# A change to a kernel

A Trainium2 kernel in raw Bass for eight cores. Each change is traced through the code before it is run; then its result is given, and at the end why.

## The inputs

From the reference program:

~~~python
D_MODEL = 1024
BATCH = 16
SEQ = 2048
DEPTH = 2
SSD_WIDTH = D_MODEL
SSD_HEAD_DIM = 64
SSD_HEADS = SSD_WIDTH // SSD_HEAD_DIM
SSD_GROUPS = 2
SSD_STATE = 128
SSD_CONV = 4
SSD_CHUNK = 128
SSD_CONV_DIM = SSD_WIDTH + 2 * SSD_GROUPS * SSD_STATE
ATTN_HEAD_DIM = 64
ATTN_WIDTH = D_MODEL // 2
ATTN_Q_HEADS = ATTN_WIDTH // ATTN_HEAD_DIM
ATTN_KV_HEADS = 2
WINDOW = 128
CONF_WIDTH = D_MODEL // 2
CONF_KERNEL = 31
MIX_WIDTH = SSD_WIDTH + ATTN_WIDTH + CONF_WIDTH
IN_SPLITS = (MIX_WIDTH, SSD_CONV_DIM, SSD_HEADS, ATTN_Q_HEADS * ATTN_HEAD_DIM,
             ATTN_KV_HEADS * ATTN_HEAD_DIM, ATTN_KV_HEADS * ATTN_HEAD_DIM, 2 * CONF_WIDTH)
D_IN_PROJ = sum(IN_SPLITS)
EPS = 1e-5
def setup_inputs(seed: int = 0) -> dict:
    key = jax.random.key(seed)
    ks = jax.random.split(key, 20)
    f32 = jnp.float32
    nrm = lambda k, s, sc: jax.random.normal(k, s, f32) * sc
    x = jax.random.normal(ks[0], (BATCH, SEQ, D_MODEL), f32)
    norm_w = 1.0 + nrm(ks[1], (DEPTH, D_MODEL), 0.02)
    w_in = nrm(ks[2], (DEPTH, D_MODEL, D_IN_PROJ), D_MODEL ** -0.5)
    ssd_conv_w = nrm(ks[3], (DEPTH, SSD_CONV, SSD_CONV_DIM), SSD_CONV ** -0.5)
    ssd_conv_b = nrm(ks[4], (DEPTH, SSD_CONV_DIM), 0.02)
    dt0 = jnp.exp(jax.random.uniform(ks[5], (DEPTH, SSD_HEADS), f32,
                                     math.log(1e-3), math.log(1e-1)))
    ssd_dt_bias = dt0 + jnp.log(-jnp.expm1(-dt0))
    ssd_a_log = jnp.log(jax.random.uniform(ks[6], (DEPTH, SSD_HEADS), f32, 1.0, 16.0))
    ssd_d = 1.0 + nrm(ks[7], (DEPTH, SSD_HEADS), 0.1)
    ssd_norm_w = 1.0 + nrm(ks[8], (DEPTH, SSD_WIDTH), 0.02)
    attn_sinks = nrm(ks[9], (DEPTH, ATTN_Q_HEADS), 1.0)
    conf_dw_w = nrm(ks[10], (DEPTH, CONF_KERNEL, CONF_WIDTH), CONF_KERNEL ** -0.5)
    conf_dw_b = nrm(ks[11], (DEPTH, CONF_WIDTH), 0.02)
    conf_ln_w = 1.0 + nrm(ks[12], (DEPTH, CONF_WIDTH), 0.02)
    conf_ln_b = nrm(ks[13], (DEPTH, CONF_WIDTH), 0.02)
    w_out = nrm(ks[14], (DEPTH, MIX_WIDTH, D_MODEL), MIX_WIDTH ** -0.5)
    final_norm_w = 1.0 + nrm(ks[15], (D_MODEL,), 0.02)
    return {"x": x, "norm_w": norm_w, "w_in": w_in, "ssd_conv_w": ssd_conv_w,
            "ssd_conv_b": ssd_conv_b, "ssd_dt_bias": ssd_dt_bias, "ssd_a_log": ssd_a_log,
            "ssd_d": ssd_d, "ssd_norm_w": ssd_norm_w, "attn_sinks": attn_sinks,
            "conf_dw_w": conf_dw_w, "conf_dw_b": conf_dw_b, "conf_ln_w": conf_ln_w,
            "conf_ln_b": conf_ln_b, "w_out": w_out, "final_norm_w": final_norm_w}
~~~

## The kernel

This version passes the check below. Parts that the changes do not touch are left out, as marked.

~~~python
from contextlib import ExitStack
import numpy as np
import concourse.bass as bass
import concourse.mybir as mybir
from concourse.bass_utils import run_bass_kernel_spmd
F32 = mybir.dt.float32
BF16 = mybir.dt.bfloat16
AF = mybir.ActivationFunctionType
ALU = mybir.AluOpType
D_MODEL = 1024
SEQ = 2048
BATCH = 16
NCORES = 8
T = 512
NCH = 4
NSLOT = 22
SLOT = 4096
EPS = 1e-5
# ... lines 19 to 21 left out
FILL_S = [
    [["o0"], ["o1"], ["q0"], ["o2"], ["o3"], ["q1"]],
    [["o4"], ["o5"], ["q2"], ["cg0"], ["ca0"], ["yt0", "q3", "cg1"]],
    [["o6"], ["o7"], ["ca1", "cg2"], ["ca2"], ["cg3"], ["yt1", "ca3"]],
    [["zc0"], ["zc1"], ["zc2"], ["zc3"], ["za0"], ["yt2", "za1", "za2", "za3"]],
]
PRE_A = ["ht0", "ht1", "ht2", "ht3"]
FILL_A = [
    ["z0", "v0", "v1", "x0", "x1", "x2", "cv0", "k0", "c0", "x3", "c1", "pt0", "x4", "pt1", "yt3", "c2"],
    ["x5", "pv0", "cv1", "c3", "x6", "cv2", "c4", "pt2", "x7", "c5", "pt3", "x8", "cv3", "c6"],
    ["x9", "pv1", "z1", "c7", "z2", "c8", "pt4", "c9", "pt5", "lr0", "z3", "z4"],
    ["x10", "pv2", "x11", "c10", "z5", "c11", "pt6", "ct0", "ct1", "z6", "pt7", "ct2", "ct3", "z7", "pv3"],
]
FIRST_A = [
    ["v0", "v1", "k0", "x0", "x1", "x2", "c0", "x3", "c1", "x4", "c2"],
    ["x5", "c3", "x6", "c4", "x7", "c5"],
# ... lines 38 to 44 stand in the diff
PER = dict(
    h=4, hT=4, kT=2, v1=2, dtr=2, dt=7, dte=2, xin=12, xh=12, xt=12, xbcT=12, gz=8, kzh=1, vh=1, qT=4, gza=4, gzc=4,
    sig=4, cin=4, Dh=1, cvt=4, bn=8, lnl=1, lnr=1, nmr=1, cn=4, csl=4, yTc=4, R=2, lrs=9, s1=4, xs=4, Btm=4, ea=4,
    xdt=4, cbm=4, lt=8, LT=8, xdd=8, M=8, yop=4, yo=4, ydp=4, yb=12, stp=4, S=4, Sd=4, Sbf=4, xsD=4, gs=8, gsl=4, gsr=4,
    ys=8, yT=4, sc=16, mm=8, ngm=16, pex=32, es=8, den=16, psc=32, ptc=8, oT=4, xres=8, ssq=4, ssl=2,
    rstd=2, fsq=4, fsl=2, frs=2, fx=4,
)
EVICT = {"o": "xres", "za": "gza", "zc": "gzc", "cg": "sig", "ca": "cin", "q": "qT", "cv": "cvt", "yt": "yT", "ht": "hT",
         "k": "kT", "v": "dtr", "x": "xin", "c": "xbcT", "ct": "csl", "z": "gz", "pt": "ptc", "pv": "oT",
         "lr": "lrs"}
# ... lines 55 to 63 stand in the diff
        return ["kv"]
    if k == "x":
        return ["X%d" % (i // 4)]
    if k == "c":
        return ["D%d" % (i // 6)]
    if k == "z":
        return ["Z%d" % (i // 4)]
    return [k] if k in ("q", "za", "zc", "cg", "ca") else []
def cols_of(b):
    return 3072 if b[0] == "D" else 2048 if b == "M4" else SLOT
def used(ap, b):
    return V(ap, [[512, 8], [1, 272]]) if b == "kv" else ap[:, 0:cols_of(b)]
# ... lines 76 to 84 stand in the diff
        self.layers = list(layers)
        nc = self.nc = bass.Bass("TRN2", target_bir_lowering=False)
        ntok = n_sc * T
        L = nlayers_total
        dt_ = nc.dram_tensor
        self.x_d = dt_("x", [ntok, D_MODEL], F32, kind="ExternalInput").ap()
        self.wpack = dt_("wpack", [L, NSLOT, 128, SLOT], F32, kind="ExternalInput").ap()
        self.pvec = dt_("pvec", [L, 128, 44], F32, kind="ExternalInput").ap()
        self.bvec = dt_("bvec", [L, 64], F32, kind="ExternalInput").ap()
        self.cbias = dt_("cbias", [L, 128, 512], F32, kind="ExternalInput").ap()
        self.fnw_d = dt_("fnw", [1, D_MODEL], F32, kind="ExternalInput").ap()
        self.taps_d = dt_("taps", [128, 656], F32, kind="ExternalInput").ap()
        self.cmat_d = dt_("cmat", [128, 1176], F32, kind="ExternalInput").ap()
        self.y_d = dt_("y", [ntok, D_MODEL], F32, kind="ExternalOutput").ap()
        self.wbf = dt_("wbf", [L, NSLOT, 128, SLOT], BF16).ap()
        self.xmid = [dt_("xmid%d" % l, [ntok, D_MODEL], F32).ap() for l in range(L)]
        self.steps = [(sc, l) for l in self.layers for sc in range(n_sc)]
        self.N = len(self.steps)
        self._plan()
        self._alloc()
    def _plan(self):
        self.gaps, self.units = {}, []
        for n in range(-1, self.N):
            if n >= 0:
                for j in range(NCH):
                    for p in range(6):
# ... lines 111 to 124 stand in the diff
                    self.where[(u.dn, b)] = len(self.loads)
                    self.loads.append((u.dn, b))
                    self.first_unit.append(u.idx)
                self.last_unit[self.where[(u.dn, b)]] = u.idx
        self.slot_of, self.follows, self.freed, held = [], [], {}, [None] * NR
        for g in range(len(self.loads)):
            s = min(range(NR), key=lambda i: -1 if held[i] is None else self.last_unit[held[i]])
            self.slot_of.append(s)
            self.follows.append(held[s])
            if held[s] is not None:
# ... lines 135 to 137 left out
        self.casts0 = ["wa", "wb", "wc", "wd"]
        self.landed, count = [], {}
        for g in range(len(self.loads)):
            name = ("rca%d" if g in self.first else "rld%d") % self.slot_of[g]
            count[name] = count.get(name, 0) + 16
# ... lines 143 to 145 left out
        self.xluse = [("n", 0, j) for j in range(2)]
        for n in range(self.N):
            if n + 1 < self.N:
# ... lines 149 to 167 stand in the diff
    def ends(self, n):
        return self.steps[n][0] % (SEQ // T) == SEQ // T - 1 or self.steps[n][0] == self.n_sc - 1
# ... lines 170 to 173 left out
    def _alloc(self):
# ... lines 175 to 182 left out
        self.fnw = sb("fnwb", [128, D_MODEL], F32)
# ... lines 184 to 188 left out
        self.xr_all = sb("xr", [128, 4, 512], F32)
        self.xr = [self.xr_all[:, i, :] for i in range(4)]
        self.ss = sb("ss", [128, 8], F32)
        self.fs = sb("fs", [128, 8], F32)
        self.junk = sb("junk", [128, 1024], BF16)
        self.h01 = sb("h01", [128, 2, 1024], BF16)
        self.hT = sb("hT", [128, 8, T], BF16)
# ... lines 196 to 216 left out
        self.Sst = sb("S", [128, 1024], F32)
# ... lines 218 to 239 left out
        self.aH, self.aL, self.aS, self.aR = [self.xs_tm[:, 256 * i:256 * i + 256] for i in range(4)]
        self.stage = self.ybuf
# ... lines 242 to 247 stand in the diff
        self.Mst = [V(self.gza, [[1, 2048]]), V(self.gzc, [[1, 2048]]), V(self.cin, [[1, 2048]]), V(xr, [[1, 2048]]),
                    V(xr, [[1, 2048]], 2048), V(self.Pm, [[1, 2048]]), V(self.h01, [[1, 2048]]), V(xl[0], [[1, 2048]]),
                    V(xl[1], [[1, 2048]])]
    def _sems(self, stack):
        names = list(PER) + ["fu", "cst", "ini", "bvi", "cbi", "bld"]
# ... lines 253 to 259 stand in the diff
    def wait_ge(self, e, name, value):
        key = (id(e), name)
        if value > self.seen.get(key, 0):
            e.wait_ge(self.sem[name], value)
            self.seen[key] = value
    def then_inc(self, inst, name, by=1):
        inst.then_inc(self.sem[name], by)
    def at(self, name, n, k):
        return n * PER[name] + k
    def unit_done(self, e, name, dn):
        self.wait_ge(e, "fu", self.of[(name, dn)].idx + 1)
    def evicted(self, e, u):
        if u.kind == "v":
            self.wait_ge(e, "v1", self.at("v1", u.dn, u.i + 1))
        per = 2 if u.kind in ("k", "lr") else 1
        self.wait_ge(e, EVICT[u.kind], self.at(EVICT[u.kind], u.dn, per * (u.i + 1)))
# ... lines 276 to 278 left out
    def xrow(self, e, dn, j):
        if dn == 0 and j >= 2:
            self.wait_ge(e, "x0%d" % j, 16)
# ... lines 282 to 285 left out
    def kept(self, e, l, b):
        if l == self.layers[0]:
            self.wait_ge(e, "wc%d_%d" % (l, WBLK[b]), 32 if b in ("M0", "M1", "M2", "M3") else 16)
# ... lines 289 to 291 left out
    def ring_free(self, e, g):
        f = self.follows[g]
        if f is not None:
# ... lines 295 to 301 left out
    def xsrc(self, n):
        l = self.layers.index(self.steps[n][1])
        return self.x_d if l == 0 else self.xmid[l - 1]
    def rows(self, t, n, j):
        sc = self.steps[n][0]
# ... lines 307 to 313 stand in the diff
                sp.dma_start(out=used(self.wbf[l0, WBLK[b]], b), in_=used(self.ring[self.slot_of[g]], b)).then_inc(
                    self.sem["wc%d_%d" % (l0, WBLK[b])], 16)
        for g in self.freed.get(u.idx, []):
            if g not in self.first:
# ... lines 318 to 322 left out
                sp.dma_start(out=used(self.ring[s], b), in_=used(self.wbf[l, WBLK[b]], b)).then_inc(self.sem["rld%d" % s], 16)
        if u.kind == "x" and dn == 0 and 1 <= u.i <= 9:
            self.sp_M(sp, u.i - 1)
        if u.name in ("x10", "x11") and dn == 0:
            i = u.i - 10
            self.wait_ge(sp, "bld", i + 1)
            sp.dma_start(out=self.wbf[l0, WBLK["D%d" % i]][:, 0:3072], in_=self.D0[i]).then_inc(
# ... lines 330 to 345 stand in the diff
            m = n - self.n_sc
            for half in halves:
                r = m * 8 + half * 4 + j
                self.wait_ge(sp, "xst%d" % (r % 4), 16 * (r // 4 + 1))
    def sp_xr(self, sp, n, k):
        if not 0 <= n < self.N:
            return
        half, j = divmod(k, 4)
        r = n * 8 + k
        if n == 0:
            self.kept(sp, self.layers[0], "M1")
            self.kept(sp, self.layers[0], "M2")
        self.sp_mid(sp, n, j, [half])
# ... lines 359 to 364 stand in the diff
        if i >= 2:
            k2, n2, j2 = self.xluse[i - 2]
            if k2 == "n":
                self.wait_ge(sp, "h", self.at("h", n2, j2 + 1))
            else:
                self.wait_ge(sp, "fy%d" % (i % 2), 16 * self.fy_count(i - 2))
        if kind == "n":
            if n == 1:
                self.kept(sp, self.layers[0], "M3")
                self.kept(sp, self.layers[0], "M4")
            self.sp_mid(sp, n, j, [0, 1])
            src = self.xsrc(n)
        else:
            for half in range(2):
                r = n * 8 + half * 4 + j
                self.wait_ge(sp, "xst%d" % (r % 4), 16 * (r // 4 + 1))
            src = self.xmid[-1]
        sp.dma_start(out=self.xl[i % 2], in_=self.rows(src, n, j)).then_inc(self.sem["xl%d" % (i % 2)], 16)
    def fy_count(self, i):
        return sum(1 for k in range(i % 2, i + 1, 2) if self.xluse[k][0] == "f")
    def sp_rel(self, sp, n):
        self.wait_ge(sp, "cin", self.at("cin", n, 4))
        self.wait_ge(sp, "Dh", self.at("Dh", n, 0))
        for gg in range(4):
            for p in range(4):
                sp.dma_start(out=V(self.Dt[p * 32:(p + 1) * 32, gg, 8:9], [[4 * 136, 4], [1, 128]]),
                             in_=V(self.cin[gg * 32:(gg + 1) * 32, 0, p * 128:p * 128 + 1], [[T, 4], [1, 128]])).then_inc(
                                 self.sem["rel"], 16)
    def sp_M(self, sp, k):
        l0, b = self.layers[0], 13 + k // 2
        self.wait_ge(sp, "bld", 3 + k)
        sp.dma_start(out=self.wbf[l0, b][:, (k % 2) * 2048:(k % 2 + 1) * 2048], in_=self.Mst[k]).then_inc(
            self.sem["wc%d_%d" % (l0, b)], 16)
    def sp_program(self, sp):
        for j in range(2):
            self.sp_xl(sp, ("n", 0, j))
        sp.dma_start(out=self.stage, in_=self.cmat_d[:, 0:1024]).then_inc(self.sem["dcm"], 16)
        for j in range(2, 4):
            sp.dma_start(out=self.x0[j - 2], in_=self.rows(self.x_d, 0, j)).then_inc(self.sem["x0%d" % j], 16)
        for l in self.layers:
            sp.dma_start(out=self.pv[l], in_=self.pvec[l]).then_inc(self.sem["dpv%d" % l], 16)
        sp.dma_start(out=self.taps, in_=self.taps_d).then_inc(self.sem["dtap"], 16)
        for l in self.layers:
            sp.dma_start(out=self.bv[l], in_=self.bvec[l:l + 1, :].partition_broadcast(128)).then_inc(self.sem["dbv%d" % l], 16)
        sp.dma_start(out=self.stage2[:, 0:144], in_=self.cmat_d[:, 1024:1168]).then_inc(self.sem["dnm"], 16)
        sp.dma_start(out=self.scl, in_=self.cmat_d[:, 1168:1176]).then_inc(self.sem["dscl"], 16)
# ... lines 411 to 417 stand in the diff
                    for u in self.gaps.get((n, "S", j, p), []):
                        self.sp_unit(sp, u)
            for a in range(-1, NCH):
                for u in self.gaps.get((n, "A", a, 0), []):
# ... lines 422 to 428 stand in the diff
        if self.step > 0 and self.later:
            l, b, q = self.later.pop(0)
            rows = slice(32 * q, 32 * q + 32)
            pool.dma_start(out=self.wbf[l, WBLK[b]][rows], in_=self.wpack[l, WBLK[b]][rows]).then_inc(
                self.sem[self.group[(l, b)][0]], 16)
    def pool_first(self, pool, now):
        l0 = self.layers[0]
        while self.due and self.due[0][0] <= now:
# ... lines 437 to 439 left out
            pool.dma_start(out=used(self.ring[self.slot_of[g]], b), in_=used(self.wpack[l0, WBLK[b]], b)).then_inc(
                self.sem["rca%d" % self.slot_of[g]], 16)
# ... lines 442 to 448 left out
    def pool_store(self, pool, n, k):
        if not 0 <= n < self.N:
            return
        half, j = divmod(k, 4)
        r = n * 8 + k
        l = self.layers.index(self.steps[n][1])
        self.wait_ge(pool, "xres", self.at("xres", n, k + 1))
        pool.dma_start(out=self.rows(self.xmid[l], n, j)[:, half * 512:(half + 1) * 512], in_=self.xr[r % 4]).then_inc(
            self.sem["xst%d" % (r % 4)], 16)
    def pool_y(self, pool, m, j):
        i = self.xlidx[("f", m, j)]
        self.wait_ge(pool, "fx", self.at("fx", self.fin_no(m), j + 1))
        pool.dma_start(out=self.rows(self.y_d, m, j), in_=self.xl[i % 2]).then_inc(self.sem["fy%d" % (i % 2)], 16)
# ... lines 462 to 477 left out
    def pool_S(self, pool, n, j):
# ... lines 479 to 485 left out
        self.then_inc(pool.tensor_tensor(out=S3, in0=S3, in1=cdb, op=ALU.mult), "Sd")
# ... lines 487 to 496 left out
    def pool_A(self, pool, n):
        dn = n + 1
# ... lines 499 to 512 left out
        for a in range(NCH):
            for u in self.gaps[(n, "A", a, 0)]:
                if u.kind == "x":
# ... lines 516 to 518 left out
                if n < 0:
                    self.due += [(u.idx + 8, g) for g in self.freed.get(u.idx, []) if g in self.first]
                    self.pool_first(pool, u.idx)
            if n >= 0 and a == 1:
                self.unit_done(pool, "cv3", n)
                if self.ends(n):
                    self.then_inc(pool.memset(self.Dt[:, :, 0:8], 0.0), "Dh")
# ... lines 526 to 532 stand in the diff
            for p in range(2):
                self.pool_R(pool, dn, p)
        if n < 0:
            self.pool_first(pool, len(self.units))
    def pool_program(self, pool):
# ... lines 538 to 541 left out
        self.due = [(0, g) for g in sorted(self.first) if self.follows[g] is None]
        self.pool_first(pool, 0)
        self.wait_ge(pool, "ini", 8)
        for n in range(-1, self.N):
            self.step = n
            if n >= 0:
                for l in {self.steps[n][1]}:
                    self.wait_ge(pool, "dbv%d" % l, 16)
                for j in range(NCH):
                    self.pool_S(pool, n, j)
                    if n == 0:
                        b = self.casts0[j]
                        pool.dma_start(out=self.wbf[l0, WBLK[b]], in_=self.wpack[l0, WBLK[b]]).then_inc(
                            self.sem["wc%d_%d" % (l0, WBLK[b])], 16)
                    self.pool_cast(pool)
            if n + 1 < self.N and self.steps[n + 1][1] != l0:
                while self.later:
                    self.pool_cast(pool)
# ... lines 560 to 569 stand in the diff
            k, i, dn, bank = u.kind, u.i, u.dn, u.bank
# ... lines 571 to 577 stand in the diff
                self.wait_ge(pe, "oT", self.at("oT", dn, j + 1))
                for q in range(2):
                    w3 = V(self.wslot(pe, dn, "wabcd"[0] + "abcd"[2 * half + q]), [[512, 8], [1, 512]])
# ... lines 581 to 583 left out
            elif k in ("q", "zc", "cg", "ca", "za", "x", "k"):
                b = {"x": "X%d" % (i // 4), "k": "kv"}.get(k, k)
                s3 = V(self.wslot(pe, dn, b), [[512, 8], [1, 512]])
                self.wait_ge(pe, "hT", self.at("hT", dn, 4))
                c0 = (i % 4) * 128
                for kc in range(8):
                    m = pe.matmul(ps[:, bank, :], lhsT=s3[:, kc, c0:c0 + 128], rhs=hT[:, kc, :], start=(kc == 0), stop=(kc == 7))
            elif k == "z":
                s3 = V(self.wslot(pe, dn, "Z%d" % (i // 4)), [[512, 8], [1, 512]])
                j = i % 4
                self.wait_ge(pe, "hT", self.at("hT", dn, j + 1))
# ... lines 595 to 597 left out
            elif k == "v":
                s3 = V(self.wslot(pe, dn, "kv"), [[512, 8], [1, 512]])
                self.wait_ge(pe, "hT", self.at("hT", dn, 2 * i + 2))
# ... lines 601 to 617 left out
            elif k == "cv":
                l = self.steps[dn][1]
                self.wait_ge(pe, "cbi", 5 * (self.layers.index(l) + 1))
                self.wait_ge(pe, "rel", 256 * (dn + 1))
# ... lines 622 to 658 left out
            elif k == "yt":
# ... lines 660 to 662 left out
            elif k == "ht":
# ... lines 664 to 667 left out
    def pe_program(self, pe):
        ps, psb, xbcT = self.ps, self.psb, self.xbcT
        self.wait_ge(pe, "cst", 3)
        for n in range(-1, self.N):
            if n >= 0:
                for j in range(NCH):
                    self.pe_S(pe, n, j)
# ... lines 675 to 681 stand in the diff
        self.wait_ge(pe, "xbcT", self.at("xbcT", n, 12))
        self.wait_ge(pe, "dt", self.at("dt", n, 7))
# ... lines 684 to 698 left out
        for hh in range(2):
            if hh:
                self.wait_ge(pe, "LT", self.at("LT", n, 2 * j + 1))
            elif j:
                self.wait_ge(pe, "S", self.at("S", n, j))
# ... lines 704 to 737 left out
    def pe_A(self, pe, n, a):
        ps = self.ps
        if n >= 0:
# ... lines 741 to 747 left out
            for b in range(4):
                if b == 2:
                    self.wait_ge(pe, "S", self.at("S", n, 4))
# ... lines 751 to 754 left out
        self.pe_units(pe, self.gaps[(n, "A", a, 0)])
    def act_units(self, act, us):
# ... lines 757 to 762 stand in the diff
            self.wait_ge(act, "fu", u.idx + 1)
            if k == "q":
                self.wait_ge(act, "sc", self.at("sc", dn, 0))
                o = act.copy(self.qT[:, i, :], pb)
            elif k == "za":
                self.wait_ge(act, "oT", self.at("oT", dn, 0))
                self.kept(act, self.layers[0], "M0")
                o = act.activation(out=self.gza[:, i, :], in_=pb, func=AF.Silu)
            elif k == "zc":
                self.wait_ge(act, "yTc", self.at("yTc", dn, 0))
                self.kept(act, self.layers[0], "M0")
                o = act.activation(out=self.gzc[:, i, :], in_=pb, func=AF.Silu)
            elif k == "cg":
                self.wait_ge(act, "cin", self.at("cin", dn, i))
                self.wait_ge(act, "cbi", 5 * len(self.layers))
                o = act.activation(out=self.sig, in_=pb, func=AF.Tanh, scale=0.5)
# ... lines 779 to 783 left out
            elif k == "ct":
                self.wait_ge(act, "yTc", self.at("yTc", dn, max(i - 1, 0)))
                o = act.activation(out=self.csl[:, i % 2, :], in_=self.psb[:, u.bank, 0:T], func=AF.Silu,
                                   scale=pv[:, 36 + i:37 + i], bias=pv[:, 40 + i:41 + i])
            elif k == "k":
# ... lines 789 to 791 left out
                self.then_inc(act.copy(kz[0:64, 0, 128:640], pb[0:64, :]), "kT")
# ... lines 793 to 801 left out
    def act_norm(self, act, dn, pr):
        ss = self.ss
        for j in (2 * pr, 2 * pr + 1):
# ... lines 805 to 808 left out
            self.then_inc(act.activation(out=self.junk, in_=x, func=AF.Square, accum_out=ss[:, j:j + 1]), "ssq")
        sl = slice(4 + 2 * pr, 6 + 2 * pr)
        self.wait_ge(act, "ssq", self.at("ssq", dn, 2 * pr + 2))
        self.then_inc(act.activation(out=ss[:, sl], in_=ss[:, 2 * pr:2 * pr + 2], func=AF.Ln, scale=1.0 / D_MODEL, bias=EPS), "ssl")
        self.wait_ge(act, "ssl", self.at("ssl", dn, pr + 1))
        self.then_inc(act.activation(out=ss[:, sl], in_=ss[:, sl], func=AF.Exp, scale=-0.5), "rstd")
    def act_fin(self, act, m, pr):
        fs, k = self.fs, self.fin_no(m)
        for j in (2 * pr, 2 * pr + 1):
            i = self.xlidx[("f", m, j)]
            self.wait_ge(act, "xl%d" % (i % 2), 16 * (i // 2 + 1))
            self.wait_ge(act, "fx", self.at("fx", k - 1, j + 1))
            self.wait_junk(act)
            self.njunk("fsq", self.at("fsq", k, j + 1))
            self.then_inc(act.activation(out=self.junk, in_=self.xl[i % 2], func=AF.Square, accum_out=fs[:, j:j + 1]), "fsq")
        sl = slice(4 + 2 * pr, 6 + 2 * pr)
        self.wait_ge(act, "fsq", self.at("fsq", k, 2 * pr + 2))
# ... lines 826 to 831 stand in the diff
    def njunk(self, name, value):
        self.junk_last = (name, value)
    def act_gs(self, act, n, j):
# ... lines 835 to 837 left out
        for g in range(2):
            self.then_inc(act.activation(out=self.junk[:, g * 512:(g + 1) * 512], in_=self.ybuf[:, g * 512:(g + 1) * 512],
                                         func=AF.Square, accum_out=self.gss[:, g:g + 1]), "gs")
        self.njunk("gs", self.at("gs", n, 2 * j + 2))
        self.wait_ge(act, "gs", self.at("gs", n, 2 * j + 2))
        self.then_inc(act.activation(out=self.gss[:, 2:4], in_=self.gss[:, 0:2], func=AF.Ln, scale=1.0 / 512, bias=EPS), "gsl")
        self.wait_ge(act, "gsl", self.at("gsl", n, j + 1))
        self.then_inc(act.activation(out=self.gss[:, 2:4], in_=self.gss[:, 2:4], func=AF.Exp, scale=-0.5), "gsr")
    def act_Sbf(self, act, n, j):
        self.wait_ge(act, "S", self.at("S", n, j + 1))
        self.wait_ge(act, "yop", self.at("yop", n, j + 1))
        self.then_inc(act.copy(self.Sbf, self.Sst), "Sbf")
    def act_S(self, act, n, j):
# ... lines 851 to 862 left out
        self.then_inc(act.activation(out=self.ea, in_=ps[:, 6, 384:416], func=AF.Exp), "ea")
# ... lines 864 to 875 left out
        for p in range(2 if j < 2 else 0, 6):
            if (j, p) in ((1, 5), (2, 5)) and n + 1 < self.N:
                self.act_norm(act, n + 1, j - 1)
            self.act_units(act, self.gaps[(n, "S", j, p)])
    def act_A(self, act, n, a):
        ps, sm = self.ps, self.sm
        dn = n + 1
        if a == 1 and dn < self.N:
            dts = self.dts
            self.wait_ge(act, "dt", self.at("dt", dn, 3))
            self.then_inc(act.activation(out=dts[:, 3, :], in_=dts[:, 2, :], func=AF.Exp), "dte")
            self.wait_ge(act, "dte", self.at("dte", dn, 1))
            self.then_inc(act.activation(out=dts[:, 3, :], in_=dts[:, 3, :], func=AF.Ln, bias=1.0), "dte")
# ... lines 889 to 895 stand in the diff
                self.wait_ge(act, "cn", self.at("cn", n, 0))
                self.then_inc(act.activation(out=self.rs4[:, 4:8], in_=self.rs4[:, 0:4], func=AF.Exp, scale=-0.5), "lnr")
            for hf in range(2):
                self.wait_ge(act, "ngm", self.at("ngm", n, 4 * a + 2 * hf + 1))
                if a:
                    self.unit_done(act, "pt%d" % (2 * a - 2 + hf), n)
                if n + 1 < self.N:
                    self.unit_done(act, "ht3", n + 1)
                self.kept(act, self.layers[0], "M2")
                for hd in range(4 * hf, 4 * hf + 4):
                    b, g = divmod(hd, 2)
                    self.then_inc(act.activation(out=self.Pm[:, hd, :], in_=ps[:, self.SCB[b], g * 256:(g + 1) * 256], func=AF.Exp,
                                                 scale=0.125, bias=sm[:, 1, hd:hd + 1], accum_out=sm[:, 2, hd:hd + 1]), "pex")
                self.wait_ge(act, "ngm", self.at("ngm", n, 4 * a + 2 * hf + 2))
# ... lines 910 to 917 stand in the diff
            self.act_norm(act, 0, pr)
        for l in self.layers:
            bv = self.bv[l]
            self.wait_ge(act, "dbv%d" % l, 16)
            self.then_inc(act.activation(out=bv[:, 16:32], in_=bv[:, 16:32], func=AF.Exp), "bvi")
        for l in self.layers:
            self.wait_ge(act, "dpv%d" % l, 16)
        for n in range(-1, self.N):
            if n >= 0:
                for j in range(NCH):
                    self.act_S(act, n, j)
                self.act_gs(act, n, 3)
                self.act_Sbf(act, n, 3)
# ... lines 931 to 938 stand in the diff
        ps, psb = self.ps, self.psb
        for u in us:
            k, i, dn = u.kind, u.i, u.dn
            if k not in ("o", "ca", "yt", "ht", "v", "x", "pt", "pv", "lr"):
                if k == "ct":
                    self.dve_yTc(dve, dn, i)
                continue
# ... lines 946 to 952 stand in the diff
            elif k == "ca":
                self.wait_ge(dve, "sig", self.at("sig", dn, i + 1))
                if dn:
                    self.unit_done(dve, "ct3", dn - 1)
                self.kept(dve, self.layers[0], "M1")
                self.then_inc(dve.scalar_tensor_tensor(out=V(self.cin[:, i, 0:1], [[128, 4], [1, 128]]),
                                                       in0=V(self.sig, [[1, 4], [4, 128]]), scalar=1.0,
                                                       in1=V(pb, [[1, 4], [4, 128]]), op0=ALU.add, op1=ALU.mult), "cin")
            elif k == "yt":
                if dn:
                    self.unit_done(dve, "o%d" % (4 + i), dn - 1)
                self.kept(dve, self.layers[0], "D0")
                self.kept(dve, self.layers[0], "D1")
                self.tt(dve, self.yT[:, 0:8, i * 128:(i + 1) * 128], V(psb[:, u.bank, 0:1], [[128, 8], [1, 128]]),
                        V(pv[:, 8:9], [[1, 8], [0, 128]]), ALU.mult, "yT")
# ... lines 968 to 974 left out
            elif k == "x":
# ... lines 976 to 982 left out
                self.then_inc(dve.tensor_copy(self.xbc_in[i % 3][:, 3:515], pb), "xin")
# ... lines 984 to 1018 left out
    def dve_h(self, dve, dn, pr):
        for j in (2 * pr, 2 * pr + 1):
            self.wait_ge(dve, "rstd", self.at("rstd", dn, pr + 1))
            x = self.xrow(dve, dn, j)
            if dn:
                self.unit_done(dve, "ht%d" % j, dn - 1)
                if dn > 1:
                    self.unit_done(dve, "pt7", dn - 2)
                self.kept(dve, self.layers[0], "M2")
                self.kept(dve, self.layers[0], "M3")
            self.then_inc(dve.tensor_scalar_mul(self.h[j], x, self.ss[:, 4 + j:5 + j]), "h")
    def dve_fin(self, dve, m, pr):
        k = self.fin_no(m)
        self.wait_ge(dve, "dfn", 16)
        for j in (2 * pr, 2 * pr + 1):
            i = self.xlidx[("f", m, j)]
            self.wait_ge(dve, "frs", self.at("frs", k, pr + 1))
# ... lines 1036 to 1041 stand in the diff
            self.unit_done(dve, "yt%d" % (j - 1), n)
        elif n:
            self.unit_done(dve, "yt3", n - 1)
# ... lines 1045 to 1047 left out
    def dve_S(self, dve, n, j):
# ... lines 1049 to 1053 left out
        self.tt(dve, V(self.cbTm, [[128, 2], [1, 128]]), V(ps[:, 6, 0:1], [[128, 2], [1, 128]]),
                V(self.U_b, [[0, 2], [1, 128]]), ALU.mult, "cbm")
# ... lines 1056 to 1091 left out
        if j == 3 and self.ends(n):
            self.then_inc(dve.memset(Sst, 0.0), "S")
# ... lines 1094 to 1104 left out
    def dve_dt(self, dve, dn, part):
# ... lines 1106 to 1121 left out
        self.then_inc(dve.scalar_tensor_tensor(out=dtt, in0=dtx, scalar=0.0, in1=de, op0=ALU.max, op1=ALU.add), "dt")
# ... lines 1123 to 1133 left out
    def dve_lr(self, dve, dn, pb):
# ... lines 1135 to 1142 left out
        self.then_inc(dve.tensor_copy(aH, pb[:, 0:256]), "lrs")
# ... lines 1144 to 1148 left out
        self.then_inc(dve.scalar_tensor_tensor(out=aS, in0=aH, scalar=scl[:, 0:1], in1=aL, op0=ALU.mult, op1=ALU.add), "lrs")
        self.wait_ge(dve, "lrs", l0 + 4)
        self.then_inc(dve.tensor_scalar(out=aR, in0=aS, scalar1=scl[:, 2:3], scalar2=scl[:, 3:4], op0=ALU.mult, op1=ALU.add), "lrs")
# ... lines 1152 to 1167 left out
    def dve_A(self, dve, n, a):
        ps, sm = self.ps, self.sm
        dn = n + 1
# ... lines 1171 to 1173 left out
        if n >= 0:
            bv = self.bv[self.steps[n][1]]
            for hf in range(2):
# ... lines 1177 to 1183 left out
                self.then_inc(dve.scalar_tensor_tensor(out=sm[:, 1, sl], in0=sm[:, 0, sl], scalar=-0.125,
                                                       in1=bv[:, 56 + 4 * hf:60 + 4 * hf], op0=ALU.mult, op1=ALU.min), "ngm")
                self.wait_ge(dve, "ngm", self.at("ngm", n, 4 * a + 2 * hf + 1))
                self.wait_ge(dve, "es", self.at("es", n, 2 * a))
                self.tt(dve, sm[:, 3, sl], sm[:, 1, sl], bv[:, 48 + 4 * hf:52 + 4 * hf], ALU.add, "ngm")
            if a == 0:
                self.dve_ys(dve, n, 3)
        us = self.gaps[(n, "A", a, 0)]
        scale = {}
        if n >= 0:
            names = [u.name for u in us]
            for hf in range(2):
                scale.setdefault(max(names.index("pt%d" % (2 * a + hf)) - 2, 0), []).append(hf)
# ... lines 1197 to 1209 stand in the diff
                for q in range(4):
                    self.wait_ge(dve, "bn", self.at("bn", n, q + 1))
                    self.wait_ge(dve, "lnl", self.at("lnl", n, 0))
                    self.then_inc(dve.bn_aggr(self.mv[:, q, :], self.bst[:, q, :]), "bn")
    def dve_cn(self, dve, n):
        self.wait_ge(dve, "lnr", self.at("lnr", n, 1))
        self.wait_ge(dve, "rel", 256 * (n + 1))
        for q in range(4):
            self.then_inc(dve.tensor_scalar(out=self.cn[:, q, :], in0=self.cvt[:, q, :], scalar1=self.mv[:, q, 0:1],
                                            scalar2=self.rs4[:, 4 + q:5 + q], op0=ALU.subtract, op1=ALU.mult), "cn")
        if self.fin_of(n) is not None:
            self.dve_fin(dve, self.fin_of(n), 0)
# ... lines 1222 to 1245 left out
    def dve_bias(self, dve):
        for i, l in enumerate(self.layers):
# ... lines 1248 to 1260 left out
            self.then_inc(dve.scalar_tensor_tensor(out=cb, in0=cb, scalar=self.stage[:, 0:1], in1=lo, op0=ALU.mult, op1=ALU.add),
                          "cbi")
        self.wait_ge(dve, "cbi", 5 * len(self.layers))
    def dve_program(self, dve):
# ... lines 1265 to 1271 left out
        for pr in range(2):
            self.dve_h(dve, 0, pr)
        self.wait_ge(dve, "dpv%d" % self.layers[0], 16)
        for n in range(-1, self.N):
            if n >= 0:
                for j in range(NCH):
                    self.dve_S(dve, n, j)
            self.dve_units(dve, self.gaps[(n, "A", -1, 0)])
            if n < 0:
# ... lines 1281 to 1290 stand in the diff
        self._sems(self.stack)
        self.sp_program(nc.sync)
# ... lines 1293 to 1297 left out
def _consts():
    cm = np.zeros((128, 1176), np.float32)
    idx = np.arange(128)
    cm[:, 0:128] = np.eye(128, dtype=np.float32)
    cm[:, 128:256] = (idx[:, None] <= idx[None, :])
    cm[:, 256:384] = (idx[:, None] > idx[None, :])
    cm[:, 384:512] = 1.0
    cm[:, 512:640] = np.where(idx[None, :] > idx[:, None], 0.0, NEG)
# ... lines 1306 to 1316 left out
def pack_weights(w_in, w_out, ssd_conv_w, conf_dw_w):
# ... lines 1318 to 1331 left out
    rows = list(range(1024)) + [1024 + i for i in pair] + list(range(1536, 2048))
# ... lines 1333 to 1356 left out
        for half in range(2):
# ... lines 1358 to 1403 left out
def kernel(x, norm_w, w_in, ssd_conv_w, ssd_conv_b, ssd_dt_bias, ssd_a_log, ssd_d,
# ... lines 1405 to 1417 left out
    fnw = final_norm_w.reshape(1, D_MODEL)
# ... lines 1419 to 1428 left out
~~~

## The check

Each version is built for the chip and then run in the instruction-level simulator with its race detector on. The run must end, and the outputs must be finite and agree with the reference within bounds. A version can fail by a data race, a semaphore race, a deadlock, NaN or inf, wrong values, a read of memory that it has not written, or a refusal by the build. The simulator fills memory that was never written with NaN and refuses most reads of bytes that still belong to an earlier tile.

## Change 1, to the kernel above

~~~diff
--- before.py
+++ after.py
@@ -38,7 +38,12 @@
     ["x8", "c6", "x9", "c7", "lr0", "z0", "c8", "z1", "c9", "z2"],
     ["x10", "x11", "c10", "z3", "c11", "z4", "z5", "z6", "z7"],
 ]
-LAST = ["o%d" % k for k in range(8)]
+LAST_A = [
+    ["cv0", "cv1", "cv2", "cv3", "yt3", "pt0", "pt1"],
+    ["pv0", "ct0", "ct1", "pt2", "ct2", "ct3", "pt3"],
+    ["o0", "pv1", "o1", "pt4", "o2", "pt5"],
+    ["pv2", "o3", "o4", "pt6", "o5", "pt7", "pv3", "o6", "o7"],
+]
 NEXT = ("ht", "k", "v", "x", "c", "z", "lr")
 WBLK = {"X0": 0, "X1": 1, "X2": 2, "q": 3, "ca": 4, "cg": 5, "zc": 6, "Z0": 7, "Z1": 8, "za": 9, "kv": 10, "D0": 11,
         "D1": 12, "M0": 13, "M1": 14, "M2": 15, "M3": 16, "M4": 17, "wa": 18, "wb": 19, "wc": 20, "wd": 21}
@@ -55,9 +60,10 @@
 def split(u):
     k = u.rstrip("0123456789")
     return k, int(u[len(k):])
-def blocks_of(k, i):
+def blocks_of(u):
+    k, i = u.kind, u.i
     if k == "o":
-        return ["wa", "wb"] if i < 4 else ["wc", "wd"]
+        return ["wc", "wd"] if u.half else ["wa", "wb"]
     if k == "cv":
         return ["M%d" % s for s in range(36 * i // 32, (36 * i + 35) // 32 + 1)]
     if k in ("k", "v"):
@@ -76,9 +82,10 @@
 def V(ap, dims, off=0):
     return bass.AP(ap.tensor, int(ap.offset) + off, [list(ap.ap[0])] + [list(d) for d in dims])
 class Unit:
-    def __init__(self, idx, name, dn):
+    def __init__(self, idx, name, dn, last):
         self.idx, self.name, self.dn = idx, name, dn
         self.kind, self.i = split(name)
+        self.half, self.j = (self.i % 2, self.i // 2) if last else divmod(self.i, 4)
 class Builder:
     def __init__(self, n_sc, layers, final_norm, nlayers_total=2):
         self.n_sc = n_sc
@@ -111,14 +118,13 @@
                         self._gap(n, "S", j, p, FILL_S[j][p])
             self._gap(n, "A", -1, 0, PRE_A)
             for a in range(NCH):
-                self._gap(n, "A", a, 0, FILL_A[a] if n >= 0 else FIRST_A[a])
-        self._gap(self.N, "S", 0, 0, LAST)
+                self._gap(n, "A", a, 0, FIRST_A[a] if n < 0 else LAST_A[a] if n == self.N - 1 else FILL_A[a])
         self.of = {(u.name, u.dn): u for u in self.units}
         self.loads, self.where, self.first_unit, self.last_unit = [], {}, [], {}
         for u in self.units:
             u.bank = u.idx % NF
             u.before = self.units[u.idx - NF] if u.idx >= NF else None
-            for b in blocks_of(u.kind, u.i):
+            for b in blocks_of(u):
                 if u.dn == 0 and b in ("D0", "D1"):
                     continue
                 if (u.dn, b) not in self.where:
@@ -149,19 +155,20 @@
                 self.xluse += [("n", n + 1, j) for j in range(NCH)]
             if self.fin_of(n) is not None:
                 self.xluse += [("f", self.fin_of(n), j) for j in range(NCH)]
-        self.xluse += [("f", self.N - 1, j) for j in range(NCH)]
         self.xlidx = {x: i for i, x in enumerate(self.xluse)}
     def fin_of(self, n):
         return n - 1 if n >= 1 and self.steps[n - 1][1] == self.layers[-1] else None
+    def last(self, n):
+        return int(n == self.N - 1)
     def fin_no(self, m):
         return m - self.n_sc * (len(self.layers) - 1)
     def _gap(self, n, ph, j, p, names):
         us = []
         for name in names:
             k, i = split(name)
-            dn = n - 1 if k == "o" else n + 1 if k in NEXT else n
+            dn = n - 1 if k == "o" and ph == "S" else n + 1 if k in NEXT else n
             if 0 <= dn < self.N:
-                u = Unit(len(self.units), name, dn)
+                u = Unit(len(self.units), name, dn, dn == self.N - 1)
                 self.units.append(u)
                 us.append(u)
         self.gaps[(n, ph, j, p)] = us
@@ -242,6 +249,7 @@
         self.cbst = V(self.PT.bitcast(F32), [[1, 1024]])
         self.stage2 = self.sig
         self.x0 = [V(self.xr_all, [[1, 1024]], 1024 * i) for i in range(2)]
+        self.xf = self.x0 + [V(self.hT.bitcast(F32), [[1, 1024]], 1024 * i) for i in range(2)]
         self.D0 = [V(self.yT, [[1, 3072]], 3072 * i) for i in range(2)]
         self.taps = V(self.yT.bitcast(F32), [[1, 656]], 3072)
         xr, xl = self.xr_all.bitcast(BF16), [x.bitcast(BF16) for x in self.xl]
@@ -253,7 +261,7 @@
         self.sem = {k: stack.enter_context(self.nc.semaphore("s_" + k)) for k in names}
         dmas = ["dcm", "dnm", "dscl", "dfn", "dtap", "x02", "x03"] + ["d%s%d" % (k, l) for l in self.layers for k in ("pv", "bv", "cb")]
         dmas += ["rld%d" % i for i in range(NR)] + ["rca%d" % i for i in range(NR)] + ["xl0", "xl1", "fy0", "fy1"] + ["xr%d" % i for i in range(4)]
-        dmas += ["rel"] + ["xst%d" % i for i in range(4)] + ["wc%d_%d" % (l, k) for l in self.layers[:1] for k in range(NSLOT)]
+        dmas += ["rel", "yl"] + ["xst%d" % i for i in range(4)] + ["wc%d_%d" % (l, k) for l in self.layers[:1] for k in range(NSLOT)]
         dmas += sorted({name for name, members in self.group.values()})
         self.sem.update({k: stack.enter_context(self.nc.semaphore("d_" + k)) for k in dmas})
         self.seen = {}
@@ -307,7 +315,7 @@
         return t[sc * T + j * 128: sc * T + (j + 1) * 128, :]
     def sp_unit(self, sp, u):
         n, dn, l0 = self.step, u.dn, self.layers[0]
-        for b in blocks_of(u.kind, u.i):
+        for b in blocks_of(u):
             g = self.where.get((dn, b))
             if g in self.first and self.first_unit[g] == u.idx:
                 self.wait_ge(sp, *self.landed[g])
@@ -330,16 +338,21 @@
                 self.sem["wc%d_%d" % (l0, WBLK["D%d" % i])], 16)
         if u.name == "zc1":
             self.sp_rel(sp, dn)
-        for k in {"o2": [4], "o3": [5], "o4": [6, 7]}.get(u.name, []):
-            self.sp_xr(sp, dn, k)
-        if u.name == "pv1":
-            for k in range(4):
+        if dn < self.N - 1:
+            for k in {"o2": [4], "o3": [5], "o4": [6, 7]}.get(u.name, []):
                 self.sp_xr(sp, dn, k)
+            if u.name == "pv1":
+                for k in range(4):
+                    self.sp_xr(sp, dn, k)
+        elif u.name == "cv0":
+            for j in range(NCH):
+                self.sp_xf(sp, j)
         if u.name in ("q2", "cg2") and n + 1 < self.N:
             for j in (0, 1) if u.name == "q2" else (2, 3):
                 self.sp_xl(sp, ("n", n + 1, j))
-        if u.name in ("cv1", "pv2") and self.fin_of(dn) is not None:
-            for j in (0, 1) if u.name == "cv1" else (2, 3):
+        fins = ("zc2", "pv1") if self.last(n) else ("cv1", "pv2")
+        if u.name in fins and self.fin_of(dn) is not None:
+            for j in (0, 1) if u.name == fins[0] else (2, 3):
                 self.sp_xl(sp, ("f", self.fin_of(dn), j))
     def sp_mid(self, sp, n, j, halves):
         if self.xsrc(n) is not self.x_d:
@@ -359,6 +372,15 @@
         self.wait_ge(sp, "xst%d" % (r % 4), 16 * (r // 4))
         sp.dma_start(out=self.xr[r % 4], in_=self.rows(self.xsrc(n), n, j)[:, half * 512:(half + 1) * 512]).then_inc(
             self.sem["xr%d" % (r % 4)], 16)
+    def sp_xf(self, sp, j):
+        n = self.N - 1
+        if j < 2:
+            for i in range(4):
+                self.wait_ge(sp, "xst%d" % i, 32 * n)
+        else:
+            self.unit_done(sp, "za3", n)
+        self.sp_mid(sp, n, j, [0, 1])
+        sp.dma_start(out=self.xf[j], in_=self.rows(self.xsrc(n), n, j)).then_inc(self.sem["xr%d" % j], 16)
     def sp_xl(self, sp, use):
         kind, n, j = use
         i = self.xlidx[use]
@@ -411,7 +433,7 @@
         for i, l in enumerate(self.layers):
             sp.dma_start(out=self.cbst[:, i * 512:(i + 1) * 512], in_=self.cbias[l]).then_inc(self.sem["dcb%d" % l], 16)
         sp.dma_start(out=self.fnw, in_=self.fnw_d.partition_broadcast(128)).then_inc(self.sem["dfn"], 16)
-        for n in range(-1, self.N + 1):
+        for n in range(-1, self.N):
             self.step = n
             for j in range(NCH):
                 for p in range(6):
@@ -422,7 +444,9 @@
                     self.sp_unit(sp, u)
         n = self.N - 1
         for j in range(NCH):
-            self.sp_xl(sp, ("f", n, j))
+            self.wait_ge(sp, "h", self.at("h", self.N, j + 1))
+            sp.dma_start(out=self.rows(self.y_d, n, j), in_=self.xf[j]).then_inc(self.sem["yl"], 16)
+        self.wait_ge(sp, "yl", 64)
         for i in range(2):
             self.wait_ge(sp, "fy%d" % i, 16 * sum(1 for k in range(i, len(self.xluse), 2) if self.xluse[k][0] == "f"))
     def pool_cast(self, pool):
@@ -526,7 +550,7 @@
                 else:
                     self.then_inc(pool.tensor_copy(self.Dt[:, :, 0:8], self.Dt[:, :, 128:136]), "Dh")
             m = self.fin_of(n) if n >= 0 else None
-            if m is not None and a == 2:
+            if m is not None and a == 2 - self.last(n):
                 for j in (0, 1):
                     self.pool_y(pool, m, j)
         if dn < self.N:
@@ -560,10 +584,6 @@
             self.pool_A(pool, n)
         for j in (2, 3):
             self.pool_y(pool, self.N - 2, j)
-        for k in range(8):
-            self.pool_store(pool, self.N - 1, k)
-        for j in range(NCH):
-            self.pool_y(pool, self.N - 1, j)
     def pe_units(self, pe, us):
         ps, psb, hT, yT = self.ps, self.psb, self.hT, self.yT
         for u in us:
@@ -571,7 +591,7 @@
             if u.before is not None:
                 self.evicted(pe, u.before)
             if k == "o":
-                half, j = divmod(i, 4)
+                half, j = u.half, u.j
                 cs = slice(j * 128, (j + 1) * 128)
                 self.wait_ge(pe, "yTc", self.at("yTc", dn, 4))
                 self.wait_ge(pe, "yT", self.at("yT", dn, 4))
@@ -675,7 +695,6 @@
             self.pe_units(pe, self.gaps[(n, "A", -1, 0)])
             for a in range(NCH):
                 self.pe_A(pe, n, a)
-        self.pe_units(pe, self.gaps[(self.N, "S", 0, 0)])
     def pe_S(self, pe, n, j):
         ps, psb, xbcT = self.ps, self.psb, self.xbcT
         cs = slice(j * 128, (j + 1) * 128)
@@ -757,6 +776,8 @@
         for u in us:
             k, i, dn = u.kind, u.i, u.dn
             if k in ("o", "ca", "yt", "ht", "v", "x", "pt", "pv", "lr"):
+                if k == "o" and self.last(dn) and u.half:
+                    self.act_last(act, u.j)
                 continue
             pb = self.ps[:, u.bank, :]
             pv = self.pv[self.steps[dn][1]]
@@ -826,6 +847,17 @@
         self.then_inc(act.activation(out=fs[:, sl], in_=fs[:, 2 * pr:2 * pr + 2], func=AF.Ln, scale=1.0 / D_MODEL, bias=EPS), "fsl")
         self.wait_ge(act, "fsl", self.at("fsl", k, pr + 1))
         self.then_inc(act.activation(out=fs[:, sl], in_=fs[:, sl], func=AF.Exp, scale=-0.5), "frs")
+    def act_last(self, act, j):
+        n, ss = self.N, self.ss
+        self.wait_ge(act, "xres", self.at("xres", n - 1, 2 * j + 2))
+        self.wait_ge(act, "h", self.at("h", n - 1, 4))
+        self.wait_junk(act)
+        self.njunk("ssq", self.at("ssq", n, j + 1))
+        self.then_inc(act.activation(out=self.junk, in_=self.xf[j], func=AF.Square, accum_out=ss[:, j:j + 1]), "ssq")
+        self.wait_ge(act, "ssq", self.at("ssq", n, j + 1))
+        self.then_inc(act.activation(out=ss[:, 4 + j:5 + j], in_=ss[:, j:j + 1], func=AF.Ln, scale=1.0 / D_MODEL, bias=EPS), "ssl")
+        self.wait_ge(act, "ssl", self.at("ssl", n, j + 1))
+        self.then_inc(act.activation(out=ss[:, 4 + j:5 + j], in_=ss[:, 4 + j:5 + j], func=AF.Exp, scale=-0.5), "rstd")
     def wait_junk(self, act):
         if self.junk_last is not None:
             self.wait_ge(act, *self.junk_last)
@@ -889,7 +921,7 @@
         early = 1 if a == 0 and dn < self.N else 0
         self.act_units(act, self.gaps[(n, "A", a, 0)][:early])
         if n >= 0:
-            if a == 2:
+            if a == 2 - self.last(n):
                 self.wait_ge(act, "bn", self.at("bn", n, 8))
                 self.then_inc(act.activation(out=self.rs4[:, 0:4], in_=V(self.mv[:, 0, 1:2], [[2, 4]]), func=AF.Ln, bias=EPS), "lnl")
                 self.wait_ge(act, "lnl", self.at("lnl", n, 1))
@@ -910,8 +942,8 @@
                 self.then_inc(act.activation(out=sm[:, 4, 4 * hf:4 * hf + 4], in_=sm[:, 3, 4 * hf:4 * hf + 4], func=AF.Exp), "es")
         self.act_units(act, self.gaps[(n, "A", a, 0)][early:])
         m = self.fin_of(n) if n >= 0 else None
-        if m is not None and a in (1, 3):
-            self.act_fin(act, m, a // 2)
+        if m is not None and a + self.last(n) in (1, 3):
+            self.act_fin(act, m, (a + self.last(n)) // 2)
     def act_program(self, act):
         self.junk_last = None
         for pr in range(2):
@@ -931,8 +963,6 @@
             self.act_units(act, self.gaps[(n, "A", -1, 0)])
             for a in range(NCH):
                 self.act_A(act, n, a)
-        for pr in range(2):
-            self.act_fin(act, self.N - 1, pr)
     def tt(self, dve, out, a, b, op, name):
         self.then_inc(dve.tensor_tensor(out=out, in0=a, in1=b, op=op), name)
     def dve_units(self, dve, us):
@@ -946,7 +976,13 @@
             pb = ps[:, u.bank, :]
             pv = self.pv[self.steps[dn][1]]
             self.wait_ge(dve, "fu", u.idx + 1)
-            if k == "o":
+            if k == "o" and self.last(dn):
+                x = self.xf[u.j][:, u.half * 512:(u.half + 1) * 512]
+                self.wait_ge(dve, "xr%d" % u.j, 16 * (2 * dn + 1))
+                self.tt(dve, x, pb, x, ALU.add, "xres")
+                if not u.half and u.j:
+                    self.dve_last(dve, u.j - 1)
+            elif k == "o":
                 r = dn * 8 + i
                 self.wait_ge(dve, "xr%d" % (r % 4), 16 * (r // 4 + 1))
                 self.tt(dve, self.xr[r % 4], pb, self.xr[r % 4], ALU.add, "xres")
@@ -1036,6 +1072,11 @@
             self.wait_ge(dve, "xl%d" % (i % 2), 16 * (i // 2 + 1))
             self.then_inc(dve.scalar_tensor_tensor(out=self.xl[i % 2], in0=self.xl[i % 2], scalar=self.fs[:, 4 + j:5 + j],
                                                    in1=self.fnw, op0=ALU.mult, op1=ALU.mult), "fx")
+    def dve_last(self, dve, j):
+        self.wait_ge(dve, "rstd", self.at("rstd", self.N, j + 1))
+        self.wait_ge(dve, "dfn", 16)
+        self.then_inc(dve.scalar_tensor_tensor(out=self.xf[j], in0=self.xf[j], scalar=self.ss[:, 4 + j:5 + j], in1=self.fnw,
+                                               op0=ALU.mult, op1=ALU.mult), "h")
     def dve_ys(self, dve, n, j):
         self.wait_ge(dve, "gsr", self.at("gsr", n, j + 1))
         if j:
@@ -1197,13 +1238,15 @@
         for i, u in enumerate(us):
             for hf in scale.get(i, []):
                 self.dve_P(dve, n, a, hf)
-            if u.name == "pt4" and n >= 0:
+            if u.name == ("ct0" if self.last(n) else "pt4") and n >= 0:
                 self.dve_cn(dve, n)
+            if u.name == "pt6" and self.last(n):
+                self.dve_fin(dve, n - 1, 1)
             self.dve_units(dve, [u])
         if a == 1 and dn < self.N:
             self.dve_dt(dve, dn, 1)
         if n >= 0:
-            if a == 1:
+            if a == 1 - self.last(n):
                 for q in range(4):
                     self.wait_ge(dve, "cvt", self.at("cvt", n, 4))
                     self.then_inc(dve.bn_stats(self.bst[:, q, :], self.cvt[:, q, :]), "bn")
@@ -1281,10 +1324,7 @@
                 self.dve_start(dve)
             for a in range(NCH):
                 self.dve_A(dve, n, a)
-        self.dve_fin(dve, self.N - 2, 1)
-        self.dve_units(dve, self.gaps[(self.N, "S", 0, 0)])
-        for pr in range(2):
-            self.dve_fin(dve, self.N - 1, pr)
+        self.dve_last(dve, 3)
     def build(self):
         nc = self.nc
         self.stack = ExitStack()
~~~

### Trace

1. The diff, in order.
   - `LAST` becomes `LAST_A`: step N-1 runs its own `o0`..`o7` inside phase A.
   - `blocks_of` takes the unit. `Unit` gains `half, j`, interleaved as (i%2, i//2) for dn = N-1.
   - `_gap` gives an "A"-phase `o` dn = n. The ("f", N-1, j) uses leave `xluse`.
   - `xf`: two views of `xr_all`, two F32 views of `hT`. New semaphore `yl`.
   - SP: `sp_xf` at `cv0`; final-norm loads move to `zc2`/`pv1`; final stores come from `xf`.
   - Pool: `pool_y` at a = 1 in the last step; tail stores removed.
   - PE: `half, j` come from the unit; tail removed.
   - ACT: `act_last`, LayerNorm at a = 1, `act_fin` at a = 0 and 2.
   - DVE: in-place `o` eviction, `dve_last`, `dve_cn` at `ct0`, `bn` at a = 0, `dve_fin(n-1, 1)` at `pt6`.

2. Indices. In the last step `o0`..`o7` are (half, j) = (0,0), (1,0), (0,1) ... (1,3). `blocks_of` gives wc, wd for half 1. The PE names `"abcd"[2 * half + q]`: half 1 gives c, d, so they agree. Four blocks are live together from `o0` to `o7`. The ring picks the slot with the earliest `last_unit`. `FILL_A` already keeps X, Z, kv and M blocks live together, so four is no new peak. NR is left out. The S-phase `o` of step N-1 has dn = N-2 and keeps `divmod(i, 4)`.

3. Do the new views fit? `hT` is 8·512 BF16 = 8192 B a partition, which is two rows of 1024 F32. `xr_all` is 4·512 F32, also two such rows. Both fit exactly.

4. Who still uses the `xf[0]`, `xf[1]` bytes? Each step makes 8 stores, two per `xst` semaphore, so steps 0..N-2 give 32(N-1) each. `sp_xf` waits `32 * n` on all four with n = N-1. A finished store implies that its load and its add are finished. Closed.

5. Who still reads `hT`? For dn = N-1, x, k, v and z run in phase A of step N-2; q, cg, ca, zc and za run in S. The last of them in `FILL_S` is `za3`. SP waits `unit_done(sp, "za3", n)` before j = 2. The Trainium skill's TensorE page states that matmuls complete in program order, so that count covers the earlier readers. No `ht` unit of dn = N exists to write again.

6. `xr` counts. Steps 0..N-2 give 32(N-1) on each; `sp_xf` adds 16. DVE waits `16 * (2 * dn + 1)` = 32(N-1)+16. Could an older load meet part of this? All older loads finished under step 4 before the new issue. `if dn < self.N - 1` removes the old loads of the last step. Closed.

7. The `xmid` source: `sp_mid(n, j, [0, 1])` waits both halves of the row's store. Closed.

8. Counts of `act_last`. `ssq` has PER 4: after N steps 4N, and the wait is 4N+j+1. `ssl` and `rstd` have PER 2: 2N, then one per j, with waits 2N+j+1. `h` has PER 4: 4N, then `dve_last` adds one, and SP waits 4N+j+1. All agree. `xres` is incremented in order o0..o7, so 8(N-1)+2j+2 means both halves of row j. The wait for `h` at 4N protects `ss` against `dve_h`.

9. Same-engine hazards. Square, Ln and Exp are separated by waits on `ssq` and `ssl`; `wait_junk` covers `junk`. `dve_last` overwrites `xf[j]` only after `rstd`, which follows ACT's read and, through `xres`, both DVE adds. The store follows `h`. The operands are PSUM plus SBUF, or two SBUF inputs starting at partition 0; legal on VectorE.

10. Phase A, a = 0. ACT does both halves of `pex`, evicts `cv0`..`cv3`, then runs `act_fin(m, 0)`. DVE does `dve_ys(n, 3)`, scales P before units 3 and 4, evicts `yt3`, `pt0`, `pt1`, then waits `cvt` 4. ACT's evictions do not depend on that DVE wait. The `xl` rows come from SP at `zc2`. That load waits `fy` of ("f", N-3, 2) or its twin, which an ordinary step already waits for at `q2`, earlier in S. Does this close a cycle? No.

11. a = 1. ACT waits `bn` 8, which DVE makes at the end of a = 0; then `lnl`, `lnr`, `pex`. DVE: `pv0`; at `ct0` first P half 0 (index 3-2 = 1), then `dve_cn` with `lnr` and `rel`, then `dve_fin(N-2, 0)` on `frs` from a = 0. PE's `ct0` follows `cn`, ACT makes `csl`, DVE makes `yTc`. Half 1 scales at index 4, before `pt3` at 6. Pool's `pool_y` at a = 1 waits `cv3` and `fx`, both produced here.

12. Does the early `cn` overwrite something? The `ca` branch writes `cin` after `ct3` of the previous step, and `dve_cn` waits `rel`, which fits `cn` sharing `cin`; `rel` is complete then. The layouts of `cn`, `cvt` and `csl`, and the `cv` eviction waits, are left out. `cv1`..`cv3` now precede `yt3`; `cv0` already did.

13. a = 2. Units: o0, pv1, o1, pt4, o2, pt5. `o0` needs `yTc` 4 and `yT` 4, produced in a = 1 and a = 0, and `oT` 1 from `pv0`. `o2` needs `oT` 2 from `pv1`, which precedes it. DVE at `o2` calls `dve_last(0)`, needing `act_last(0)`, which ACT runs at `o1` after its `pex`, with `xres` 2 already there. `act_fin(m, 1)` then needs the `xl` rows sent by SP at `pv1`, whose `fy` wait is met by Pool's a = 1 stores.

14. a = 3. `o4` (j = 2) follows `pv2`; `o6` (j = 3) follows `pv3`. P halves scale at indices 1 and 3, before `pt6` and `pt7`. `dve_last(1)` at `o4` needs `act_last(1)` at `o3`; `dve_last(2)` at `o6` needs `act_last(2)` at `o5`; `dve_last(3)` ends the program after `o7`. In each pair ACT needs only an eviction that DVE has already issued. `dve_fin(n-1, 1)` at `pt6` has its `frs` from a = 2.

15. SP at `cv0` stalls for `za3` and the stores of step N-2. `o7` of that step is in S, j = 2. The Pool lines that place those stores are left out; the printed ones show no wait that would need SP beyond `cv0`.

16. Tail. `yl` reaches 64 from four stores. `fy` counts only uses left in `xluse`, and `pool_y(N-2, 2..3)` remains. Nothing printed asks for `xlidx` of ("f", N-1, j) or for a gap of step N.

17. Weighing: no counter, order or alias on the printed lines fails. The riskiest access is the load of `xf[2]`, `xf[3]` over `hT`, closed by `self.unit_done(sp, "za3", n)`. Some risk remains in the left-out aliases of step 12. The forecast is a pass.

Verdict before the run: it passes the check (chance of passing: 82 in 100).

### Result

The version passed the check. It also gave the right result on a Trainium2 chip.

## Why change 1 passed

A near version deadlocked:

~~~text
DeadlockException: Deadlock detected!
simulate(): machine quiescent with 5 timeline(s) still parked — deadlock:
  Core 0: DVE waits for ACT, ACT waits for DVE.
  Core 0: DVE is stuck at I-35878 (EventSemaphore, just before kernel.py:1079): s_frs (Sem169) is 13 and must be >= 15. ACT I-28511 (Activation, kernel.py:861) would add 1, but comes 5 instructions after I-28506, where ACT is stuck; 4 more instructions would add to it.
[cut]
~~~

From that version to this one:

~~~diff
--- before.py
+++ after.py
@@ -445,5 +445,5 @@
         n = self.N - 1
         for j in range(NCH):
-            self.wait_ge(sp, "fx", self.at("fx", self.fin_no(n), j + 1))
+            self.wait_ge(sp, "h", self.at("h", self.N, j + 1))
             sp.dma_start(out=self.rows(self.y_d, n, j), in_=self.xf[j]).then_inc(self.sem["yl"], 16)
         self.wait_ge(sp, "yl", 64)
@@ -849,15 +849,14 @@
         self.then_inc(act.activation(out=fs[:, sl], in_=fs[:, sl], func=AF.Exp, scale=-0.5), "frs")
     def act_last(self, act, j):
-        n, fs = self.N - 1, self.fs
-        k = self.fin_no(n)
-        self.wait_ge(act, "xres", self.at("xres", n, 2 * j + 2))
-        self.wait_ge(act, "fx", self.at("fx", k - 1, 4))
+        n, ss = self.N, self.ss
+        self.wait_ge(act, "xres", self.at("xres", n - 1, 2 * j + 2))
+        self.wait_ge(act, "h", self.at("h", n - 1, 4))
         self.wait_junk(act)
-        self.njunk("fsq", self.at("fsq", k, j + 1))
-        self.then_inc(act.activation(out=self.junk, in_=self.xf[j], func=AF.Square, accum_out=fs[:, j:j + 1]), "fsq")
-        self.wait_ge(act, "fsq", self.at("fsq", k, j + 1))
-        self.then_inc(act.activation(out=fs[:, 4 + j:5 + j], in_=fs[:, j:j + 1], func=AF.Ln, scale=1.0 / D_MODEL, bias=EPS), "fsl")
-        self.wait_ge(act, "fsl", self.at("fsl", k, j + 1))
-        self.then_inc(act.activation(out=fs[:, 4 + j:5 + j], in_=fs[:, 4 + j:5 + j], func=AF.Exp, scale=-0.5), "frs")
+        self.njunk("ssq", self.at("ssq", n, j + 1))
+        self.then_inc(act.activation(out=self.junk, in_=self.xf[j], func=AF.Square, accum_out=ss[:, j:j + 1]), "ssq")
+        self.wait_ge(act, "ssq", self.at("ssq", n, j + 1))
+        self.then_inc(act.activation(out=ss[:, 4 + j:5 + j], in_=ss[:, j:j + 1], func=AF.Ln, scale=1.0 / D_MODEL, bias=EPS), "ssl")
+        self.wait_ge(act, "ssl", self.at("ssl", n, j + 1))
+        self.then_inc(act.activation(out=ss[:, 4 + j:5 + j], in_=ss[:, 4 + j:5 + j], func=AF.Exp, scale=-0.5), "rstd")
     def wait_junk(self, act):
         if self.junk_last is not None:
@@ -1075,8 +1074,8 @@
                                                    in1=self.fnw, op0=ALU.mult, op1=ALU.mult), "fx")
     def dve_last(self, dve, j):
-        k = self.fin_no(self.N - 1)
-        self.wait_ge(dve, "frs", self.at("frs", k, j + 1))
-        self.then_inc(dve.scalar_tensor_tensor(out=self.xf[j], in0=self.xf[j], scalar=self.fs[:, 4 + j:5 + j], in1=self.fnw,
-                                               op0=ALU.mult, op1=ALU.mult), "fx")
+        self.wait_ge(dve, "rstd", self.at("rstd", self.N, j + 1))
+        self.wait_ge(dve, "dfn", 16)
+        self.then_inc(dve.scalar_tensor_tensor(out=self.xf[j], in0=self.xf[j], scalar=self.ss[:, 4 + j:5 + j], in1=self.fnw,
+                                               op0=ALU.mult, op1=ALU.mult), "h")
     def dve_ys(self, dve, n, j):
         self.wait_ge(dve, "gsr", self.at("gsr", n, j + 1))
~~~

The easiest break is the cycle between ACT and DVE. `LAST_A[2]` puts o1 and o2 before the second half of the previous step's final norm. DVE at o2 calls `dve_last(0)`, which needs ACT's `act_last(0)` from o1. Yet DVE runs `dve_fin(n - 1, 1)` only at pt6, one phase later, and ACT runs `act_fin(m, 1)` only at the end of a = 2.

The near version kept both norms on `frs`, `fs` and `fx`. Its `act_last` waited for `fx` at `k - 1, 4`, which includes the increments of the pt6 call. DVE stood at the `frs` wait of `dve_last`. With N = 16, so k = 7, the needed 15 is 2·7+1, for j = 0. The 13 is six complete norms (12) plus the first half of the seventh. The message does not print ACT's wait, but the code settles it. Before the Exp of line 861, `act_last` waits on DVE only for `xres` and `fx`, and DVE at o2 is already past the adds of o0 and o1. The `fx` wait stands five instructions before that Exp, with Square, the `fsq` wait, Ln and the `fsl` wait between.

Here `act_last` waits for `self.wait_ge(act, "h", self.at("h", n - 1, 4))`, that is 64, reached when the last step's inputs were normalised. `dve_last(0)` waits for `rstd` 33, and 32 come from ordinary steps. Statistics go in `ss`, so neither wait depends on pt6. The deciding rule, that each engine passes its waits in program order, shows in the code and the message.

The trace in hindsight. The forecast was right. Steps 8, 13 and 14 together decided it: the `ssq`, `ssl`, `rstd` and `h` counts, `act_last(0)` at o1 before `dve_last(0)` at o2, and `dve_fin(n-1, 1)` later at pt6. The trace never stated that the separate counters are what break a cycle.

Step 2 is false in "Four blocks are live together from `o0` to `o7`": wc and wd are first used at o1, wa and wb last at o6, so all four overlap from o1 to o6. Step 14 is false in "ACT needs only an eviction": `act_last` also waits for `h` 64 and for `junk`. Step 11 is false in "both produced here": `cv3` is a unit of `LAST_A[0]`, so it is done in a = 0, and only `fx` is produced in a = 1.

Steps 2 (NR), 12 and 15 rested partly on left-out lines. The pass settles their doubts about ring slots, `cn` aliases and Pool stores for the version run.

To carry over. When a final step's work is moved ahead of the previous step's unfinished work on two engines, check whether a shared running semaphore makes the early work wait for increments that the same engines issue only later.
